# A change to a kernel

A Trainium2 kernel in raw Bass. Each change is traced through the code before it is run; then its result is given, and at the end why.

## The inputs

From the reference program:

~~~python
D_MODEL = 2048
BATCH = 1
SEQ = 256
DEPTH = 1
CTX_LEN = 256
GRID_W = 64
POOL_W = 1024
POOL_WINDOWS = (2, 4, 8, 16)
POOL_GROUP = POOL_W // len(POOL_WINDOWS)
GDN_HEADS = 8
GDN_DK = 128
GDN_DV = 128
GDN_W = GDN_HEADS * GDN_DV
CONV_W = 4
CONV_LEFT = 2
CHUNK = 64
D_FF = 5632
N_MOD = 9
EPS = 1e-6
COL_QKV = POOL_W
COL_Z = COL_QKV + 3 * GDN_W
COL_BA = COL_Z + GDN_W
IN_COLS = COL_BA + 4 * GDN_HEADS
kernel_name = "hybrid_pool_gdn_macaron_dit_block"
_drawn_inputs = setup_inputs
def setup_inputs(seed: int = 0) -> dict:
    key = jax.random.key(seed)
    ks = jax.random.split(key, 20)
    f32 = jnp.float32
    D = D_MODEL
    nrm = lambda k, s, sc: jax.random.normal(k, s, f32) * sc
    dt = jnp.exp(jax.random.uniform(ks[9], (DEPTH, 2, GDN_HEADS), f32, np.log(1e-3), np.log(1e-1)))
    return {
        "x": nrm(ks[0], (BATCH, SEQ, D), 1.0),
        "c": nrm(ks[1], (BATCH, D), 1.0),
        "ctx": nrm(ks[2], (BATCH, CTX_LEN, D), 1.0),
        "c_ctx": nrm(ks[3], (D,), 1.0),
        "w_ada": nrm(ks[4], (DEPTH, D, N_MOD * D), 0.3 * D ** -0.5),
        "b_ada": nrm(ks[5], (DEPTH, N_MOD * D), 0.01),
        "norm_g": 1.0 + nrm(ks[6], (DEPTH, 3, D), 0.05),
        "w_in": nrm(ks[7], (DEPTH, D, IN_COLS), D ** -0.5),
        "conv_w": nrm(ks[8], (DEPTH, CONV_W, 3 * GDN_W), CONV_W ** -0.5),
        "a_log": jnp.log(jax.random.uniform(ks[10], (DEPTH, 2, GDN_HEADS), f32, 1.0, 16.0)),
        "dt_bias": dt + jnp.log(-jnp.expm1(-dt)),
        "o_norm_g": 1.0 + nrm(ks[11], (DEPTH, GDN_DV), 0.05),
        "w_pool": nrm(ks[12], (DEPTH, len(POOL_WINDOWS), POOL_GROUP, POOL_GROUP), POOL_GROUP ** -0.5),
        "pool_scale": 1.0 + nrm(ks[13], (DEPTH, POOL_W), 0.1),
        "w_out": nrm(ks[14], (DEPTH, D, D), D ** -0.5),
        "ffn_w_in": nrm(ks[15], (DEPTH, 2, D, 2 * D_FF), D ** -0.5),
        "ffn_w_out": nrm(ks[16], (DEPTH, 2, D_FF, D), D_FF ** -0.5),
        "final_g": 1.0 + nrm(ks[17], (D,), 0.05),
    }
def setup_inputs(seed=0):
    import zlib
    import numpy as np
    out = dict(_drawn_inputs(seed))
    spreads = {}
    factors = {'ctx': 5.425,
     'c_ctx': 8.0,
     'b_ada': 8.0,
     'norm_g': 6.74,
     'a_log': 4.65,
     'dt_bias': 2.745,
     'o_norm_g': 8.0,
     'pool_scale': 6.762}
    for name, (base, spread) in spreads.items():
        noise = np.random.default_rng([zlib.crc32(name.encode()), seed]).standard_normal(out[name].shape)
        drawn = base * np.exp(spread * noise) if base else spread * noise
        out[name] = __import__('jax').numpy.asarray(drawn.astype(out[name].dtype))
    for name, factor in factors.items():
        out[name] = (out[name] * factor).astype(out[name].dtype)
    return out
~~~

## The kernel

This version passes the check below. Parts that the changes do not touch are left out, as marked.

~~~python
from contextlib import ExitStack
import numpy as np
import concourse.bass as bass
from concourse import mybir
F32 = mybir.dt.float32
F32R = mybir.dt.float32r
ALU = mybir.AluOpType
ACT = mybir.ActivationFunctionType
ds = bass.ds
P = 128
D = 2048
KT = D // P
SEQ = 256
NTOK = 2 * SEQ
# ... lines 15 to 27 left out
EPS = 1e-6
TILE_K = 2
# ... lines 30 to 32 left out
HL = 4
AHEAD = HL - 1
K_TILES = KT // TILE_K
# ... lines 36 to 45 left out
GROUPS = D_FF // (GROUP_FF * P)
PAIRS = GROUP_FF // 2
N_OUT = D // TILE_N
OUT_TILES = GROUP_FF // TILE_K
UP_TILES = PAIRS * K_TILES
GROUP_TILES = UP_TILES + N_OUT * OUT_TILES
# ... lines 52 to 55 left out
LAST = GROUPS - 1
assert PIECE_FROM + PIECE_BOTH + PIECE_ONE == LAST
T_FFN1 = 0
T_HEADS = T_FFN1 + GROUPS * GROUP_TILES
T_POOL = T_HEADS + HEADS * K_TILES
T_WOUT = T_POOL + POOL_W // TILE_N * K_TILES
T_FFN2 = T_WOUT + 2 * KT
T_END = T_FFN2 + GROUPS * GROUP_TILES
def transfers(t):
# ... lines 65 to 68 left out
    base = T_FFN1 if t < T_HEADS else T_FFN2
# ... lines 70 to 88 left out
BLK = 32
# ... lines 90 to 107 left out
C_ONE = C_SEL + 2
C_POSR = C_ONE + 1
C_POSC = C_POSR + 8 * (SEQ // GRID_W)
C_IDENT = C_POSC + 8 * GRID_W
# ... lines 112 to 118 left out
        both = np.concatenate([np.sin(e), np.cos(e)], axis=-1).astype(np.float32)
# ... lines 120 to 159 left out
def build(nc, xT, ctxT, cols_in, ada_in_w, masks_in, pools_in, w_out_t, w_ada, w_in, a_log, dt_bias,
# ... lines 161 to 172 left out
    with es:
# ... lines 174 to 179 left out
        ps = es.enter_context(nc.psum_tensor("ps", [P, 8, 512], F32))
# ... lines 181 to 203 left out
        n_ms = sb("n_ms", [P, 4])
# ... lines 205 to 207 left out
        ones = cols[:, C_ONE:C_ONE + 1]
        sel = cols[:, C_SEL:C_SEL + 2]
        cols_c = cols[:, C_CONV:C_CONV + 105]
        with ExitStack() as st:
# ... lines 212 to 214 left out
            ub, sq = sg, hf
            rb = sg[:, 0, 0:SEQ]
# ... lines 217 to 233 left out
        with ExitStack() as mix:
# ... lines 235 to 243 left out
            XL = sb("XL", [P, BLK, BLK], stack=mix)
# ... lines 245 to 283 left out
                S = sb("S", [P, 2, P], stack=two)
# ... lines 285 to 296 left out
        ada_used, arow_set, mini_done, cols_set = (
            sem("ada_used"), sem("arow_set"), sem("mini_done"), sem("cols_set"))
# ... lines 299 to 302 left out
        sq_done, nacc_done, stat_pe, ms_done, rstd_done, rb_done = (
            sem("sq_done"), sem("nacc_done"), sem("stat_pe"), sem("ms_done"), sem("rstd_done"), sem("rb_done"))
# ... lines 305 to 308 left out
        gated = [sem(f"gated{i}") for i in range(3)]
        down_done = [sem(f"down_done{i}") for i in range(2)]
        fin_done, fin_pool, fin_scaled, rb_set, out_done = (
            sem("fin_done"), sem("fin_pool"), sem("fin_scaled"), sem("rb_set"), sem("out_done"))
# ... lines 313 to 348 left out
        NT = (NTOK, SEQ)
        def tiles(r, per, t):
            return r * per + (t + 1)
        def loads(r, per, t):
            before = lambda n: 16 * sum(map(transfers, range(n % RAW, n + 1, RAW)))
            if isinstance(r, int) and r == 0:
                return before(t)
            return r * (before(t + per) - before(t)) + before(t)
        def bc(ap, n):
            return ap.unsqueeze(1).broadcast_to([P, n, ap.shape[-1]])
        def col(kind, q, d, h):
            return gp[:, kind, q, d * HEADS + h:d * HEADS + h + 1]
        def steps(r, s, i):
            return r * (2 * KT) + ((s - PIECE_FROM) * 2 * KT + 2 * i + 4)
        def gates(f, r, s, n):
            return r * PER_DOWN[f] + ((s + 1) * PER_DOWN[f] + n * NB[f])
        @block.sync
        def _(sp):
            sp.sem_inc(lo_done, RAW)
            sp.sem_inc(tile_used, HL)
            for i in range(3):
                sp.sem_inc(gated[i], PER_DOWN[i])
# ... lines 371 to 390 left out
            def group_loads(f, r, s, base):
                for j in range(UP_TILES):
                    load(r, GROUP_TILES, base + j, up_source(f, r, s, *divmod(j, K_TILES)))
                for j in range(N_OUT * OUT_TILES):
                    load(r, GROUP_TILES, base + UP_TILES + j, down_source(f, r, s, *divmod(j, OUT_TILES)))
# ... lines 396 to 418 left out
            for t in range(13, 2 * GROUP_TILES):
# ... lines 420 to 423 left out
            with sp.Fori(0, GROUPS - 2) as r:
                group_loads(0, r, 2, 2 * GROUP_TILES)
# ... lines 426 to 447 left out
            def gate_rows(h):
# ... lines 449 to 453 left out
                sp.dma_start(gcb[:], rows[h:h + 1].broadcast_to([P, 2, NTOK])).then_inc(HS["gcb_in"], 16)
# ... lines 455 to 503 left out
            for h in range(HEADS + 2):
                for k in range(K_TILES):
                    if h < HEADS:
                        load(0, 0, T_HEADS + h * K_TILES + k,
# ... lines 508 to 552 left out
            with sp.Fori(0, GROUPS) as g:
                group_loads(1, g, 0, T_FFN2)
            for k, n, made in ((5, 4, fin_done), (0, 5, fin_pool), (9, 4, fin_done), (13, 3, fin_done)):
                sp.wait_ge(made, n if made is fin_pool else k + n - FIN_POOL)
# ... lines 557 to 559 left out
        def _(pe):
            mm, turn = nc.tensor.matmul, nc.tensor.transpose
            def product(out, ah, al, bh, bl, first, last):
                mm(out, ah, bh, start=first, stop=False)
                mm(out, ah, bl, start=False, stop=False)
                return mm(out, al, bh, start=False, stop=last)
            def ada_quarter(q, bank, buf, arrived, count):
                pe.wait_ge(arrived, count)
                for c_ in range(KT // ADA_Q):
                    n = mm(ps[32 * c_:32 * (c_ + 1), bank, 0:ADA_W], cpad[:, ADA_Q * q + c_, :], buf[:, c_, :],
                           start=(q == 0), stop=(q == ADA_Q - 1))
                n.then_inc(ada_used, 1)
            def ada_columns(i, bank):
# ... lines 573 to 575 left out
                for b in range(2):
                    n = mm(ps[:, bank, 2 * b:2 * b + 2], arow[:, i % 2, b * P:(b + 1) * P], sel,
                           start=True, stop=True)
# ... lines 579 to 590 stand in the diff
                    i = mm(ps[:, bank, t * P:(t + 1) * P], n_rstd[:, t:t + 1].broadcast_to([P, P]), ident,
                           start=True, stop=True)
                i.then_inc(rb_done, 1)
            def reduce(b):
                for m in range(4 * b, 4 * b + 4):
                    s, c_ = divmod(m, PB)
                    i = mm(ps[:, 7, m:m + 1], acc[:, s, c_ * P:(c_ + 1) * P], ones, start=True, stop=True)
                return i
            def up_tile(f, r, t, p, k):
                pe.wait_ge(lo_done, tiles(r, GROUP_TILES, t) + RAW)
# ... lines 601 to 607 left out
            def down_block(f, r, t, n, ht_h, ht_l, ready=None):
# ... lines 609 to 619 left out
                if n == 0:
                    for k in range(OUT_TILES):
                        if ready is not None:
                            pe.wait_ge(F[f]["h_ready"], ready(k))
                        pe.wait_ge(lo_done, tiles(r, GROUP_TILES, t + k) + RAW)
# ... lines 625 to 627 left out
                else:
                    pe.wait_ge(lo_done, tiles(r, GROUP_TILES, t + OUT_TILES - 1) + RAW)
# ... lines 630 to 632 left out
            def first_groups():
                pe.wait_ge(cpad_set, 2)
                for i in range(ADA_SS):
# ... lines 636 to 643 left out
                    if i == 4:
                        norm(0, NTOK, 7)
                    k = FIRST_TILES.get(i)
                    if k is not None:
# ... lines 648 to 672 left out
                for g, (ht_h, ht_l) in enumerate(((hth, htl), (hth1, htl1))):
                    for n in range(N_OUT):
                        if g == 0 and n < 2:
                            pe.wait_ge(F[0]["hf_done"], 2 * GROUP_FF - 2 + 2 * n)
                        elif n < 2:
                            pe.wait_ge(gated[0], gates(0, 0, g - 1, n + 3))
                        else:
                            pe.wait_ge(gated[0], gates(0, 0, g, n - 1))
                        down_block(0, 0, 2 * UP_TILES + (g * N_OUT + n) * OUT_TILES, n, ht_h, ht_l,
                                   lambda k: (g + 1) * GROUP_FF)
            def group(f, r, s, base, x_base=None, reduced=False):
                for p in range(PAIRS):
                    pe.wait_ge(gated[f], gates(f, r, s - 1, 3 + p))
                    if p == 1 and reduced:
                        pe.wait_ge(red_out, r + (s - PIECE_FROM))
                    for k in range(K_TILES):
                        if x_base is not None and p == 0:
                            pe.wait_ge(x_ready, x_base + 2 * k + 2)
                        up_tile(f, r, base + p * K_TILES + k, p, k)
                        if reduced and p == 0 and 1 <= k <= 4:
                            if k == 1:
                                pe.wait_ge(acc_done, steps(r, s - 1, KT))
                                pe.wait_ge(gated[f], gates(f, r, s - 1, 4))
                            i = reduce(k - 1)
                            if k == 4:
                                i.then_inc(red_pe, 1)
                for n in range(N_OUT):
                    if n < 2:
                        pe.wait_ge(F[f]["hf_done"], r * GROUP_FF + (s * GROUP_FF + 2 * (n + 1)))
                    else:
                        pe.wait_ge(gated[f], gates(f, r, s, n - 1))
                    down_block(f, r, base + UP_TILES + n * OUT_TILES, n, hth, htl,
                               (lambda k: r * GROUP_FF + (s * GROUP_FF + TILE_K * (k + 1))) if n == 0 else None)
# ... lines 706 to 715 left out
            def out_heads(d, heads):
                t = T_WOUT + KT + d
                if heads[0] == 0:
                    pe.wait_ge(lo_done, tiles(0, 0, t) + RAW)
                    pe.wait_ge(gated[2], PER_DOWN[2] + (KT - 1 if d == 0 else KT if d < 4 else KT + d - 3))
# ... lines 721 to 727 left out
            def token_tile(n, k):
# ... lines 729 to 736 left out
                for a in range(TILE_K):
                    kk = TILE_K * k + a
                    w = slice(a * TILE_N, (a + 1) * TILE_N)
                    for q in range(SEQ // P):
                        x_ = slice(q * P, (q + 1) * P)
# ... lines 742 to 746 left out
            def head_tile(h, k):
                t = T_HEADS + h * K_TILES + k
                first, last = k == 0 and h, k == K_TILES - 1
                pe.wait_ge(lo_done, tiles(0, 0, t) + RAW)
                def part(q, a):
                    kk, nt = TILE_K * k + a, (SEQ, NTOK, NTOK, SEQ)[q]
# ... lines 753 to 927 left out
            def scan(h, fill):
# ... lines 929 to 935 left out
                for s in range(4):
                    if s:
# ... lines 938 to 940 left out
                        for d in range(2):
                            q = SCAN[d][s]
                            i = mm(blk(4 + 2 * d, 0), s_khT[:, sl, q, :], S[:, d, :], start=True, stop=True)
                            if s >= 2:
                                if s == 3:
                                    wait("o_set", 3 + d)
                                i = mm(blk(5 + 2 * d, 0), s_q[:, sl, q * P:(q + 1) * P], S[:, d, :],
# ... lines 948 to 959 left out
                    for d in range(2):
# ... lines 961 to 966 left out
                        done(mm(blk(4 + 2 * d, 1), FI[:, sl, 4 * d + q, :], rhs, start=True, stop=True), "pe_vn")
# ... lines 968 to 977 left out
                    for d in range(2):
                        q = SCAN[d][s]
                        wait("vn_set", 2 * s + d + 1)
                        if s < 3:
                            done(mm(blk(4 + 2 * d, 2), s_kd[:, sl, 3 * d + s, :], vn[:, d, :],
                                    start=True, stop=True), "pe_kv")
                        if s >= 2:
                            wait("o_set", 4 * (s - 2) + d + 1)
                            done(mm(blk(5 + 2 * d, 1), s_aq[:, sl, 2 * d + q, :], vn[:, d, :],
# ... lines 987 to 991 left out
            def pool_means(g):
# ... lines 993 to 997 left out
                for c_ in range(2):
                    for q in range(2):
                        i = mm(ps[:, MEAN_BANK[g], c_ * SEQ:(c_ + 1) * SEQ], u[:, g, q, c_ * P:(c_ + 1) * P],
                               pg[:, q, g, :], start=(q == 0), stop=(q == 1))
                i.then_inc(pool_pe, 1)
            def pool_linear(g):
# ... lines 1004 to 1006 left out
                for c_ in range(2):
                    for q in range(2):
                        i = mm(ps[:, LINEAR_BANK[g], c_ * SEQ:(c_ + 1) * SEQ], wp[:, g, q, c_ * P:(c_ + 1) * P],
                               u[:, g, q, :], start=(q == 0), stop=(q == 1))
                i.then_inc(pool_pe2, 1)
            def fill_item(n):
# ... lines 1013 to 1017 left out
                else:
# ... lines 1019 to 1021 left out
                    elif half == 0:
                        pe.wait_ge(gated[2], PER_DOWN[2] + d - 1)
                    out_half(d, 0, half)
            first_groups()
# ... lines 1026 to 1032 stand in the diff
                head_tile(0, k)
                decay_tile(k)
            for h in range(HEADS - 1):
                prep(h, lambda k: head_tile(h + 1, k))
# ... lines 1037 to 1050 left out
            out_heads(1, range(HEADS - 1))
            turn_out(HEADS - 1)
            out_heads(2, range(HEADS - 1))
            for d in range(3):
# ... lines 1055 to 1064 stand in the diff
            def split(r, per, t):
                if t >= T_END:
                    return
                act.wait_ge(raw_in[t % RAW], loads(r, per, t))
                act.wait_ge(tile_used, tiles(r, per, t))
                nc.scalar.copy(wh[:, t % HL, :], raw[:, t % RAW, :]).then_inc(hi_done, 1)
            def start():
                act.dma_start(cols[:], cols_in).then_inc(cols_ready, 16)
                for b in range(2):
                    k = slice(8 * b, 8 * b + 8)
                    act.dma_start(h_lat[:, k, :], xT[:, k, :]).then_inc(x_in[b], 16)
# ... lines 1076 to 1085 stand in the diff
                     (adac[:, 0, 3 * KT:4 * KT],))
            def high(n, k):
                act.wait_ge(v_done, KT * n + k + 1)
# ... lines 1089 to 1092 left out
            def load_piece(r, s, i, width):
                act.wait_ge(acc_done, steps(r, s, i - 1))
                if width == 1:
                    src = w_ada_v[:, i, ds(r * HALF + (3 * D + (s - PIECE_FROM) * HALF), HALF)]
                    act.dma_start(abuf[:, i % 2, 0, :], src).then_inc(abuf_in[i % 2], 16)
                else:
                    off = 5 * D + (s - PIECE_FROM - PIECE_BOTH) * 2 * HALF
                    src = w_ada_v[:, i, ds(r * (2 * HALF) + off, 2 * HALF)]
                    act.dma_start(abuf[:, i % 2].rearrange("p s n -> p (s n)"), src).then_inc(abuf_in[i % 2], 16)
            def hidden(f, r, s, last, p, ht_h):
                m = F[f]
                nt = NT[f]
                act.wait_ge(tile_used, last + HL)
                for b in range(2):
                    fn(sg[:, b, 0:nt], ps[:, 4 * p + b, 0:nt], ACT.Silu).then_inc(m["silu_done"], 1)
# ... lines 1108 to 1116 stand in the diff
                    if j in (K_TILES - 1, 2 * K_TILES - 1):
                        hidden(f, r, s, tiles(r, GROUP_TILES, base + j), j // K_TILES, hth)
                    if early is not None and j == 10:
                        early()
                    if closing is not None and j >= UP_TILES and j % OUT_TILES == 0:
                        closing((j - UP_TILES) // OUT_TILES)
            def decay_weights():
                act.wait_ge(red_out, PIECE_BOTH + PIECE_ONE)
                act.dma_start(wba[:], w_in_v[:, :, COL_BA:COL_BA + N_BA]).then_inc(ba_in, 16)
# ... lines 1126 to 1134 stand in the diff
                ba = ps[:, 7, 0:4 * N_BA].rearrange("p (t n) -> p t n", t=4)
                fn(gp[:, BETA], ba[:, :, 0:16], ACT.Sigmoid).then_inc(prep_act, 1)
                fn(rowc[:, 1, :], rowc[:, 1, :], ACT.Exp).then_inc(prep_act, 1)
# ... lines 1138 to 1154 left out
            def evacuate(h):
# ... lines 1156 to 1161 left out
                act.wait_ge(tile_used, T_HEADS + (h + 1) * K_TILES + HL)
# ... lines 1163 to 1165 left out
            def prep(h, t0):
# ... lines 1167 to 1171 left out
                split(0, 0, t0 + AHEAD)
                wait("conv", CONV_W)
                done(fn(kT[:], kT[:], ACT.Silu), "act_in")
                split(0, 0, t0 + 1 + AHEAD)
                if h == 0:
                    decay_prep()
                split(0, 0, t0 + 2 + AHEAD)
# ... lines 1179 to 1187 left out
                split(0, 0, t0 + 3 + AHEAD)
# ... lines 1189 to 1200 left out
                split(0, 0, t0 + 4 + AHEAD)
# ... lines 1202 to 1206 left out
                if h == 0:
                    split(0, 0, t0 + 5 + AHEAD)
# ... lines 1209 to 1211 left out
                if h:
                    split(0, 0, t0 + 5 + AHEAD)
                split(0, 0, t0 + 6 + AHEAD)
                split(0, 0, t0 + 7 + AHEAD)
# ... lines 1216 to 1281 left out
            def fill_item(n):
# ... lines 1283 to 1293 left out
                if 8 <= n < 8 + 2 * KT and n % 2 == 0:
                    split(0, 0, T_WOUT + (n - 8) // 2 + AHEAD)
# ... lines 1296 to 1298 left out
            for k in range(8):
                square(0, k, 2)
            act.wait_ge(h_set, 2)
            act.wait_ge(x_in[3], 16)
            for k in range(8, KT):
                square(0, k, 2)
            for t in range(AHEAD):
                split(0, 0, t)
            for t in range(2 * GROUP_TILES):
# ... lines 1308 to 1310 left out
                split(0, 0, t + AHEAD)
# ... lines 1312 to 1314 left out
            with act.Fori(0, PIECE_BOTH) as r:
                group(0, r, PIECE_FROM, PIECE_FROM * GROUP_TILES, width=1)
            with act.Fori(0, PIECE_ONE) as r:
# ... lines 1318 to 1328 stand in the diff
            act.dma_start(mk[:], masks_in.rearrange("p (m n) -> p m n", n=P)).then_inc(mk_in, 16)
            for h in range(HEADS):
                evacuate(h)
                prep(h, T_HEADS + (h + 1) * K_TILES)
# ... lines 1333 to 1335 left out
            for k in range(K_TILES):
                split(0, 0, T_POOL + K_TILES + k + AHEAD)
# ... lines 1338 to 1352 left out
            for k in range(KT):
                split(0, 0, T_WOUT + KT + k + AHEAD)
                if k:
                    squares(2, 2, 1, (k - 1,))
            squares(2, 2, 1, (KT - 1,))
# ... lines 1358 to 1364 stand in the diff
            group(1, 0, LAST, T_FFN2 + LAST * GROUP_TILES, closing=lambda b: squares(3, 1, 1, range(4 * b, 4 * b + 4)))
            for k in range(FIN_POOL):
                fn(h_ctx[:, k, :], h_lat[:, k, :], ACT.Copy, scale=cols[:, C_FG + k:C_FG + k + 1]
                   ).then_inc(fin_scaled, 1)
        @block.vector
        def _(dve):
            V = nc.vector
            tt, ts, stt = V.tensor_tensor, V.tensor_scalar, V.scalar_tensor_tensor
            def split(r, per, t):
                if t >= T_END:
                    return
                dve.wait_ge(hi_done, tiles(r, per, t))
                tt(wl[:, t % HL, :], raw[:, t % RAW, :], wh[:, t % HL, :].bitcast(F32), ALU.subtract
                   ).then_inc(lo_done, 1)
            def start():
                V.memset(cpad[:], 0.0).then_inc(zeroed, 1)
                dve.wait_ge(zeroed, 1)
                dve.wait_ge(c_silu, 1)
                for s in range(2):
                    V.tensor_copy(cpad[:, :, s], cT[:, KT * s:KT * (s + 1)]).then_inc(cpad_set, 1)
                ts(b1[:], cols[:, C_B + KT:C_B + 2 * KT], 1.0, None, ALU.add).then_inc(cpad_set, 1)
                dve.wait_ge(cpad_set, 3)
            def ada_row(i, bank):
# ... lines 1388 to 1390 left out
                V.tensor_copy(arow[:, i % 2, :], ps[:, bank, 0:ADA_W]).then_inc(arow_set, 1)
            def first_columns(i):
                dve.wait_ge(mini_done, i + 1)
                ts(shift_c[:, :, i], ps[:, 6, 0:2], cols[:, C_B + i:C_B + i + 1], None, ALU.add)
                ts(scale_c[:, 0:2, i], ps[:, 6, 2:4], b1[:, i:i + 1], cols[:, C_G + i:C_G + i + 1],
                   ALU.add, ALU.mult).then_inc(cols_set, 1)
            def gate_columns(j, bank):
                dve.wait_ge(mini_done, ADA_SS + j + 1)
                for b in range(2):
                    k = 2 * j + b
                    i = ts(gate_c[:, :, k], ps[:, bank, 2 * b:2 * b + 2],
# ... lines 1402 to 1409 stand in the diff
            def scaled(n, k, bank):
                if k == 0:
                    dve.wait_ge(rb_done, n + 1)
                if k >= 2:
                    dve.wait_ge(x_ready, KT * n + k - 1)
                for s, c in enumerate(SCALE[n]):
                    c_ = slice(s * SEQ, (s + 1) * SEQ)
                    i = stt(ub[:, k % 2, c_], (h_lat, h_ctx)[s][:, k, :], scale_c[:, c, k:k + 1],
                            ps[:, bank, c_], ALU.mult, ALU.mult)
                i.then_inc(v_done, 1)
            def low(n, k):
                dve.wait_ge(xh_done, KT * n + k + 1)
                for s in range(len(SCALE[n])):
                    c_ = slice(s * SEQ, (s + 1) * SEQ)
                    i = stt(XLO[n // 2][:, k, c_], ub[:, k % 2, c_], SHIFT[n][s][:, k:k + 1],
                            XH[n // 2][:, k, c_].bitcast(F32),
                            ALU.add, ALU.subtract)
                i.then_inc(x_ready, 1)
            def normed(n, nt, bank, between):
                mean_square(n, nt, bank)
                for k in range(KT):
                    scaled(n, k, bank)
                    if k:
                        low(n, k - 1)
                        if k % 2 == 0:
# ... lines 1435 to 1440 stand in the diff
                    off = (s - PIECE_FROM - 1) * PB
                    cols_ = slice(off, off + PB) if isinstance(r, int) else ds(r * PB + off, PB)
                    i = V.tensor_copy(adac[:, :, cols_], ps[:, 7, 0:2 * PB].rearrange("p (s b) -> p s b", b=PB))
                else:
                    off = 2 * KT + (s - PIECE_FROM - PIECE_BOTH - 1) * 2 * PB
                    cols_ = slice(off, off + 2 * PB) if isinstance(r, int) else ds(r * (2 * PB) + off, 2 * PB)
                    i = V.tensor_copy(adac[:, 0, cols_], ps[:, 7, 0:2 * PB])
                i.then_inc(red_out, 1)
            def piece(r, s, i, width):
# ... lines 1450 to 1452 left out
                for b in range(2):
                    k = i if width == 2 else KT * b + i
                    c_ = cT[:, k:k + 1]
                    src = abuf[:, i % 2, b if width == 2 else 0, :]
                    if i == 0:
                        n = ts(acc[:, b, :], src, c_, None, ALU.mult)
                    else:
                        n = stt(acc[:, b, :], src, c_, acc[:, b, :], ALU.mult, ALU.add)
                    n.then_inc(acc_done, 1)
            def modulations():
                dve.wait_ge(red_out, PIECE_BOTH + PIECE_ONE)
                b_ = C_B + 3 * KT
                tt(adac[:, 0, :], adac[:, 0, :], cols[:, b_:b_ + MOD_COLS], ALU.add).then_inc(bias_done, 1)
                tt(adac[:, 1, 0:2 * KT], adac[:, 1, 0:2 * KT], cols[:, b_:b_ + 2 * KT], ALU.add).then_inc(bias_done, 1)
                dve.wait_ge(bias_done, 2)
                for n, s, m, g in ((2, 0, KT, 1), (3, 1, KT, 1), (4, 0, 4 * KT, 2)):
                    stt(scale_c[:, n, :], adac[:, s, m:m + KT], 1.0, cols[:, C_G + g * KT:C_G + (g + 1) * KT],
                        ALU.add, ALU.mult)
                ts(gate8[:], adac[:, 0, 5 * KT:6 * KT], 0.5, None, ALU.mult).then_inc(scale_done, 1)
                dve.wait_ge(scale_done, 1)
            def hidden(f, r, s, p, ht_h, ht_l):
                m = F[f]
                nt = NT[f]
                n = s * GROUP_FF + 2 * p + 1
                for b in range(2):
                    dve.wait_ge(m["silu_done"], r * GROUP_FF + (n + b))
                    tt(hf[:, b, 0:nt], sg[:, b, 0:nt], ps[:, 4 * p + 2 + b, 0:nt], ALU.mult
                       ).then_inc(m["hf_done"], 1)
                for b in range(2):
                    dve.wait_ge(m["hh_done"], r * GROUP_FF + (n + b))
                    tt(ht_l[:, 2 * p + b, 0:nt], hf[:, b, 0:nt], ht_h[:, 2 * p + b, 0:nt].bitcast(F32),
                       ALU.subtract).then_inc(m["h_ready"], 1)
            GATE = ((gate_c[:, 0], gate_c[:, 1]), (gate8,), (adac[:, 0, 2 * KT:3 * KT],))
            def gate_out(f, r, s, n, used):
                dve.wait_ge(gated[f], gates(f, r, s - 1, n + 1))
# ... lines 1488 to 1493 left out
            def add_block(f, k, bank):
                for s_, g in enumerate(GATE[f]):
                    h_ = (h_lat, h_ctx)[s_][:, k, :]
                    stt(h_, ps[:, bank, s_ * SEQ:(s_ + 1) * SEQ], g[:, k:k + 1], h_,
                        ALU.mult, ALU.add).then_inc(gated[f], 1)
# ... lines 1499 to 1507 stand in the diff
                    if width and 5 <= j < 5 + KT:
                        piece(r, s, j - 5, width)
                    if j == 5 and then is not None:
                        then()
                    if j == 13 and late is not None:
                        late()
                    if j in (K_TILES - 1, 2 * K_TILES - 1):
                        hidden(f, r, s, j // K_TILES, hth, htl)
                    elif j >= UP_TILES and j % OUT_TILES == 0:
                        gate_out(f, r, s, (j - UP_TILES) // OUT_TILES, tiles(r, GROUP_TILES, base + j + 1))
            def decay_turn():
                dve.wait_ge(ba_done, 1)
                V.tensor_copy(baT[:], ps[0:N_BA, 4, :]).then_inc(bat_set, 1)
            def decay_prep():
# ... lines 1522 to 1530 left out
                link(tt(xg, ba[:, :, 16:32], bc(rowc[:, 0, :], 4), ALU.add))
                link(stt(e, xg, -1.0, xg, ALU.mult, ALU.max))
                dve.wait_ge(prep_act, 3)
                link(ts(r_, e, 2.0, None, ALU.add))
                link(V.reciprocal(r_, r_))
                link(tt(e, e, r_, ALU.mult))
                link(tt(s2, e, e, ALU.mult))
                link(ts(q_, s2, 1.0 / 15, None, ALU.mult))
                for o_ in (13, 11, 9, 7, 5, 3):
                    link(stt(q_, q_, 1.0 / o_, s2, ALU.add, ALU.mult))
                link(stt(q_, q_, 1.0, e, ALU.add, ALU.mult))
                link(ts(m, xg, 0.0, None, ALU.max))
                link(stt(q_, q_, 2.0, m, ALU.mult, ALU.add))
                link(stt(gp[:, G], q_, -1.0, bc(rowc[:, 1, :], 4), ALU.mult, ALU.mult))
                assert n[0] == PREP_G
            def decay_sums():
                dve.wait_ge(prep_pe, 1)
                sums = ps[:, 6, 0:128].rearrange("p (t n) -> p t n", t=4)
                V.tensor_copy(gp[:, GC], sums[:, :, 0:16]).then_inc(prep_dve, 1)
                dve.wait_ge(prep_dve, PREP_G + 1)
                tt(gp[:, EKD], sums[:, :, 16:32], gp[:, GC], ALU.subtract).then_inc(prep_dve, 1)
            def decay_rest():
                dve.wait_ge(prep_act, 6)
                stt(gp[:, NBEG], gp[:, BETA], -1.0, gp[:, EG], ALU.mult, ALU.mult).then_inc(prep_dve, 1)
# ... lines 1555 to 1557 left out
            def evacuate(h):
# ... lines 1559 to 1561 left out
                done(V.tensor_copy(pq[:, CONV_LEFT:CONV_LEFT + SEQ], ps[:, 0, 0:SEQ]), "evac_dve")
            def conv(h, n):
# ... lines 1564 to 1578 left out
                for j in range(CONV_W):
                    c = 24 * j + HEADS * c_ + h
                    tap = cols_c[:, c:c + 1]
                    src = buf[:, j:j + SEQ] if buf is pq else buf[:, :, j:j + SEQ]
                    if j == 0:
                        i = ts(dst[:], src, tap, None, ALU.mult)
                    else:
                        wait("conv", CONV_W * n + j)
                        i = stt(dst[:], src, tap, dst[:], ALU.mult, ALU.add)
# ... lines 1588 to 1654 left out
            def clear_blocks(h):
# ... lines 1656 to 1659 left out
                for t in (FI[:, 0], FI[:, 1], GI[:]):
                    V.memset(t, 0.0).then_inc(zeroed, 1)
# ... lines 1662 to 1756 left out
            def fill_item(n):
                if 1 <= n <= 8 and POOL_ITEMS[n - 1][0]:
                    g = POOL_ITEMS[n - 1][1]
                    dve.wait_ge(yp_hi, 2 * (g + 1))
                    for c_ in range(2):
                        k = 2 * g + c_
                        stt(yl[:, k, :], ps[:, LINEAR_BANK[g], c_ * SEQ:(c_ + 1) * SEQ], cols_c[:, 96 + k:97 + k],
                            yh[:, k, :].bitcast(F32), ALU.mult, ALU.subtract).then_inc(yp_lo, 1)
                if 8 <= n < 8 + 2 * KT and n % 2 == 0:
                    d = (n - 8) // 2
                    split(0, 0, T_WOUT + d + AHEAD)
# ... lines 1768 to 1774 left out
            for i in range(ADA_SS):
# ... lines 1776 to 1778 left out
                if i == 3:
                    for t in range(AHEAD):
                        split(0, 0, t)
                if i == 4:
                    mean_square(0, NTOK, 7)
# ... lines 1784 to 1791 left out
                if i in FIRST_TILES:
                    split(0, 0, FIRST_TILES[i] + AHEAD)
# ... lines 1794 to 1798 left out
            for t in range(K_TILES - 1, 2 * GROUP_TILES):
                split(0, 0, t + AHEAD)
# ... lines 1801 to 1816 left out
                    gate_out(0, 0, g, n, t + 2)
            group(0, 0, 2, 2 * GROUP_TILES, width=1)
            with dve.Fori(0, 3) as r:
                group(0, r, 3, 3 * GROUP_TILES, evac=True, width=1)
# ... lines 1821 to 1828 stand in the diff
                i = V.memset(b_, 0.0)
            i.then_inc(zeroed, 1)
            dve.wait_ge(zeroed, 2)
            for h in range(HEADS):
                evacuate(h)
                prep(h, T_HEADS + (h + 1) * K_TILES)
            for k in range(K_TILES):
                split(0, 0, T_POOL + K_TILES + k + AHEAD)
# ... lines 1837 to 1845 left out
            out_gate(HEADS - 1)
            out_low(HEADS - 1)
            for k in range(KT):
# ... lines 1849 to 1862 stand in the diff
                    ALU.mult, ALU.mult).then_inc(fin_done, 1)
        @block.gpsimd
        def _(pool):
            tt = nc.gpsimd.tensor_tensor
            def norm(n, nt):
                for k in range(1, KT - 2):
                    pool.wait_ge(sq_done, KT * n + k + 1)
                    if k == 1:
                        i = tt(nacc[:, 0:nt], sq[:, 0, 0:nt], sq[:, 1, 0:nt], ALU.add)
                    else:
# ... lines 1873 to 1879 stand in the diff
            def prep(h):
                pool.wait_ge(HS["ss_sb"], at("ss_sb", h, 1))
                power(rs[:], ssb[:], 4, "rs_set")
# ... lines 1883 to 1886 left out
                for d in range(2):
                    for s in range(3):
                        q = SCAN[d][s]
                        i = tt(kd[:, 3 * d + s, :], kh[:, q, :], col(EKD, q, d, h).broadcast_to([P, P]), ALU.mult)
# ... lines 1891 to 1912 left out
            def lanes(b, part):
# ... lines 1914 to 1924 left out
                for j in range(lo, hi):
                    rows, width = BLK - 1 - j, j + 1
                    if j:
                        pool.wait_ge(lane_step, n + 2 * j)
                    t = tm[:, 0:rows * width].rearrange("p (i c) -> p i c", c=width)
                    tt(t, LT[:, j, j + 1:BLK].unsqueeze(2).broadcast_to([P, rows, width]),
                       XL[:, j, 0:width].unsqueeze(1).broadcast_to([P, rows, width]), ALU.mult
                       ).then_inc(lane_step, 1)
                    pool.wait_ge(lane_step, n + 2 * j + 1)
                    x_ = XL[:, j + 1:BLK, 0:width]
                    tt(x_, x_, t, ALU.subtract).then_inc(lane_step, 1)
# ... lines 1936 to 1947 left out
            for b in range(2):
                pool.wait_ge(x_in[b], 16)
                lat = h_lat[:, 8 * b:8 * b + 8, :].rearrange("p k (r c) -> p k r c", c=wide)
                if b == 0:
                    add = cols[:, C_POSR:C_POSC].rearrange("p (k r) -> p k r", r=rows).unsqueeze(3)
                else:
                    add = cols[:, C_POSC:C_IDENT].rearrange("p (k c) -> p k c", c=wide).unsqueeze(2)
                tt(lat, lat, add.broadcast_to([P, 8, rows, wide]), ALU.add).then_inc(h_set, 1)
            norm(0, NTOK)
            norm(1, NTOK)
# ... lines 1958 to 1975 left out
            pool.wait_ge(rb_set, 1)
            for k in range(FIN_POOL):
                tt(h_ctx[:, k, :], h_ctx[:, k, :], rb, ALU.mult).then_inc(fin_pool, 1)
# ... lines 1979 to 1993 left out
~~~

## The check

Each version is built for the chip and then run in the instruction-level simulator with its race detector on. The run must end, and the outputs must be finite and agree with the reference within bounds. A version can fail by a data race, a semaphore race, a deadlock, NaN or inf, wrong values, a read of memory that it has not written, or a refusal by the build. The simulator fills memory that was never written with NaN and refuses most reads of bytes that still belong to an earlier tile.

## Change 1, to the kernel above

~~~diff
--- before.py
+++ after.py
@@ -579,12 +579,15 @@
                 n.then_inc(mini_done, 1)
             def norm(n, nt, bank):
                 pe.wait_ge(nacc_done, (KT - 3) * (n + 1))
-                pe.wait_ge(sq_done, KT * (n + 1))
+                pe.wait_ge(sq_done, KT * (n + 1) - 1)
                 for t in range(nt // P):
                     x_ = slice(t * P, (t + 1) * P)
                     mm(ps[:, bank, t:t + 1], nacc[:, x_], ones, start=True, stop=False)
-                    mm(ps[:, bank, t:t + 1], sq[:, 0, x_], ones, start=False, stop=False)
-                    i = mm(ps[:, bank, t:t + 1], sq[:, 1, x_], ones, start=False, stop=True)
+                    i = mm(ps[:, bank, t:t + 1], sq[:, 0, x_], ones, start=False, stop=True)
+                i.then_inc(stat_pe, 1)
+                pe.wait_ge(sq_done, KT * (n + 1))
+                for t in range(nt // P):
+                    i = mm(ps[:, bank - 1, t:t + 1], sq[:, 1, t * P:(t + 1) * P], ones, start=True, stop=True)
                 i.then_inc(stat_pe, 1)
                 pe.wait_ge(rstd_done, n + 1)
                 for t in range(nt // P):
@@ -1026,7 +1029,7 @@
             group(0, 0, 2, 2 * GROUP_TILES)
             with pe.Fori(0, GROUPS - 3) as r:
                 group(0, r, 3, 3 * GROUP_TILES, reduced=True)
-            norm(1, NTOK, 7)
+            norm(1, NTOK, 6)
             pe.wait_ge(ba_split, 1)
             for k in range(K_TILES):
                 pe.wait_ge(x_ready, KT + 2 * k + 2)
@@ -1055,10 +1058,10 @@
                 out_heads(d, range(HEADS - 1, HEADS))
             for d in range(3, KT):
                 out_heads(d, range(HEADS))
-            norm(2, SEQ, 4)
+            norm(2, SEQ, 5)
             with pe.Fori(0, GROUPS) as g:
                 group(1, g, 0, T_FFN2, x_base=2 * KT)
-            norm(3, SEQ, 4)
+            norm(3, SEQ, 5)
         @block.scalar
         def _(act):
             fn = nc.scalar.activation
@@ -1076,10 +1079,12 @@
                     act.dma_start(h_ctx[:, k, :], ctxT[:, k, :]).then_inc(x_in[2 + b], 16)
                 act.wait_ge(cols_ready, 16)
                 fn(cT[:], cols[:, C_C:C_C + 2 * KT], ACT.Silu).then_inc(c_silu, 1)
-            def square(n, k, streams):
+            def square(n, k, streams, final=None):
                 if k >= 2:
                     act.wait_ge(nacc_done, (KT - 3) * n + max(1, k - 2))
                 for s in range(streams):
+                    if final is not None:
+                        final(s)
                     i = fn(sq[:, k % 2, s * SEQ:(s + 1) * SEQ], (h_lat, h_ctx)[s][:, k, :], ACT.Square)
                 i.then_inc(sq_done, 1)
             SHIFT = ((shift_c[:, 0], shift_c[:, 1]), (adac[:, 0, 0:KT], adac[:, 1, 0:KT]),
@@ -1108,9 +1113,9 @@
                 for b in range(2):
                     act.wait_ge(m["hf_done"], r * GROUP_FF + (s * GROUP_FF + 2 * p + b + 1))
                     nc.scalar.copy(ht_h[:, 2 * p + b, 0:nt], hf[:, b, 0:nt]).then_inc(m["hh_done"], 1)
-            def group(f, r, s, base, width=0, closing=None, early=None, begun=0):
+            def group(f, r, s, base, width=0, closing=None, early=None, begun=0, left=0):
                 for j in range(GROUP_TILES):
-                    if j >= begun:
+                    if begun <= j < GROUP_TILES - left:
                         split(r, GROUP_TILES, base + j + AHEAD)
                     if width and 3 <= j < 3 + KT:
                         load_piece(r, s, j - 3, width)
@@ -1126,9 +1131,9 @@
                 act.wait_ge(ba_in, 16)
                 nc.scalar.copy(wbah[:], wba[:]).then_inc(ba_hi, 1)
             def squares(n, f, streams, blocks):
+                last = gates(f, 0, LAST if f < 2 else 1, 0)
                 for k in blocks:
-                    act.wait_ge(gated[f], gates(f, 0, LAST if f < 2 else 1, 0) + (k + 1) * streams)
-                    square(n, k, streams)
+                    square(n, k, streams, lambda s: act.wait_ge(gated[f], last + k * streams + s + 1))
             def decay_prep():
                 act.wait_ge(prep_dve, 1)
                 act.wait_ge(rowc_in, 32)
@@ -1318,11 +1323,12 @@
                 s = PIECE_FROM + PIECE_BOTH
                 group(0, r, s, s * GROUP_TILES, width=2)
             group(0, 0, LAST, LAST * GROUP_TILES, closing=lambda b: squares(1, 0, 2, range(4 * b, 4 * b + 4)),
-                  early=decay_weights)
+                  early=decay_weights, left=1)
             for k in range(K_TILES):
                 high(1, 2 * k)
                 high(1, 2 * k + 1)
-                split(0, 0, T_HEADS + k + AHEAD)
+                split(0, 0, T_HEADS + k + AHEAD - 1)
+            split(0, 0, T_HEADS + K_TILES + AHEAD - 1)
             act.wait_ge(x_ready, 2 * KT)
             act.dma_start(rowc[:, 0, :], dt_bias.rearrange("l d h -> l (d h)").broadcast_to([P, 16])).then_inc(rowc_in, 16)
             act.dma_start(rowc[:, 1, :], a_log.rearrange("l d h -> l (d h)").broadcast_to([P, 16])).then_inc(rowc_in, 16)
@@ -1358,7 +1364,9 @@
             for k in range(K_TILES):
                 high(2, 2 * k)
                 high(2, 2 * k + 1)
-                split(0, 0, T_FFN2 + k + AHEAD)
+                if k:
+                    split(0, 0, T_FFN2 + k + AHEAD - 1)
+            split(0, 0, T_FFN2 + K_TILES + AHEAD - 1)
             group(1, 0, 0, T_FFN2, begun=K_TILES)
             with act.Fori(0, GROUPS - 2) as r:
                 group(1, r, 1, T_FFN2 + GROUP_TILES)
@@ -1402,8 +1410,12 @@
                            cols[:, C_B + 2 * KT + k:C_B + 2 * KT + k + 1], 0.5, ALU.add, ALU.mult)
                 i.then_inc(cols_set, 1)
             def mean_square(n, nt, bank):
-                dve.wait_ge(stat_pe, n + 1)
-                ts(n_ms[:, 0:nt // P], ps[:, bank, 0:nt // P], 1.0 / D, EPS, ALU.mult, ALU.add).then_inc(ms_done, 1)
+                m = n_ms[:, 0:nt // P]
+                dve.wait_ge(stat_pe, 2 * n + 1)
+                ts(m, ps[:, bank, 0:nt // P], 1.0 / D, EPS, ALU.mult, ALU.add).then_inc(ms_done, 1)
+                dve.wait_ge(ms_done, 2 * n + 1)
+                dve.wait_ge(stat_pe, 2 * n + 2)
+                stt(m, ps[:, bank - 1, 0:nt // P], 1.0 / D, m, ALU.mult, ALU.add).then_inc(ms_done, 1)
             SCALE = ((0, 1), (2, 3), (4,))
             SHIFT = ((shift_c[:, 0], shift_c[:, 1]), (adac[:, 0, 0:KT], adac[:, 1, 0:KT]),
                      (adac[:, 0, 3 * KT:4 * KT],))
@@ -1435,6 +1447,7 @@
                             between(k // 2 - 1)
                 low(n, KT - 1)
                 between(KT // 2 - 1)
+                between(KT // 2)
             def reduced(r, s):
                 dve.wait_ge(red_pe, r + (s - PIECE_FROM))
                 if s <= PIECE_FROM + PIECE_BOTH:
@@ -1499,9 +1512,9 @@
             def decay_weights():
                 dve.wait_ge(ba_hi, 1)
                 tt(wbal[:], wba[:], wbah[:].bitcast(F32), ALU.subtract).then_inc(ba_split, 1)
-            def group(f, r, s, base, evac=False, width=0, then=None, late=None, begun=0):
+            def group(f, r, s, base, evac=False, width=0, then=None, late=None, begun=0, left=0):
                 for j in range(GROUP_TILES):
-                    if j >= begun:
+                    if begun <= j < GROUP_TILES - left:
                         split(r, GROUP_TILES, base + j + AHEAD)
                     if j == 5 and evac:
                         reduced(r, s)
@@ -1821,8 +1834,8 @@
             group(0, 0, 6, 6 * GROUP_TILES, evac=True, width=2)
             with dve.Fori(0, 3) as r:
                 group(0, r, 7, 7 * GROUP_TILES, evac=True, width=2)
-            group(0, 0, LAST, LAST * GROUP_TILES, evac=True, then=modulations, late=decay_weights)
-            normed(1, NTOK, 7, lambda k: split(0, 0, T_HEADS + k + AHEAD))
+            group(0, 0, LAST, LAST * GROUP_TILES, evac=True, then=modulations, late=decay_weights, left=1)
+            normed(1, NTOK, 6, lambda m: split(0, 0, T_HEADS + m + AHEAD - 1))
             dve.wait_ge(x_ready, 2 * KT)
             for b_ in (pq[:, 0:CONV_LEFT], pq[:, CONV_LEFT + SEQ:], pk[:, :, 0:CONV_LEFT],
                        pk[:, :, CONV_LEFT + SEQ:], pv[:, :, 0:CONV_LEFT], pv[:, :, CONV_LEFT + SEQ:]):
@@ -1849,14 +1862,14 @@
                 split(0, 0, T_WOUT + KT + k + AHEAD)
                 dve.wait_ge(tile_used, T_WOUT + KT + k + 1 + HL)
                 add_block(2, k, k % 4)
-            normed(2, SEQ, 4, lambda k: split(0, 0, T_FFN2 + k + AHEAD))
+            normed(2, SEQ, 5, lambda m: split(0, 0, T_FFN2 + m + AHEAD - 1) if m else None)
             group(1, 0, 0, T_FFN2, begun=K_TILES)
             with dve.Fori(0, GROUPS - 2) as r:
                 group(1, r, 1, T_FFN2 + GROUP_TILES)
             group(1, 0, LAST, T_FFN2 + LAST * GROUP_TILES)
-            mean_square(3, SEQ, 4)
+            mean_square(3, SEQ, 5)
             dve.wait_ge(rb_done, 4)
-            V.tensor_copy(rb, ps[:, 4, 0:SEQ]).then_inc(rb_set, 1)
+            V.tensor_copy(rb, ps[:, 5, 0:SEQ]).then_inc(rb_set, 1)
             dve.wait_ge(rb_set, 1)
             for k in range(FIN_POOL, KT):
                 stt(h_ctx[:, k, :], h_lat[:, k, :], cols[:, C_FG + k:C_FG + k + 1], rb,
@@ -1873,7 +1886,7 @@
                         pool.wait_ge(nacc_done, (KT - 3) * n + k - 1)
                         i = tt(nacc[:, 0:nt], nacc[:, 0:nt], sq[:, k % 2, 0:nt], ALU.add)
                     i.then_inc(nacc_done, 1)
-                pool.wait_ge(ms_done, n + 1)
+                pool.wait_ge(ms_done, 2 * n + 2)
                 tt(n_rstd[:, 0:nt // P], n_ms[:, 0:nt // P], mhalf[:, 0:nt // P], ALU.pow).then_inc(rstd_done, 1)
             def power(dst, src, n, name):
                 tt(dst, src, mhalf[:, 0:n], ALU.pow).then_inc(HS[name], 1)
~~~

### Trace

1. The diff in order.
- PE `norm`: the statistics split in two. nacc and `sq[:, 0]` go to `bank`; `sq[:, 1]` goes to `bank - 1`. `stat_pe` gets two increments per norm.
- Calls: norm 1 moves from bank 7 to 6, norms 2 and 3 from 4 to 5. `norm(0, NTOK, 7)` is not in the diff, so its second part uses bank 6.
- ACT `square` takes `final(s)`, a wait per stream, used by `squares`.
- ACT and DVE `group` take `left`. The splits around norms 1 and 2 shift by one tile, and `normed` calls `between(KT // 2)`.
- DVE `mean_square`: two instructions, two `ms_done` increments.
- The rb copy reads bank 5. Pool waits for `ms_done` 2n+2.

2. Counts. For n=0, `stat_pe` reaches 1, then 2. DVE waits for 1, increments `ms_done` to 1, waits for `ms_done` 1 and `stat_pe` 2, then makes it 2. Pool waits for 2. For n=3 the values are 7 and 8 on both semaphores. `rstd_done` stays at n+1. The extra `ms_done` wait also covers the DVE read-after-write of `m`, for which the drain is not a fence according to the Trainium skill's VectorE page.

3. Arithmetic. The first instruction gives A/D + EPS, the second B/D + m, which is the same mean. `stt` has one PSUM input, one SBUF input and an fp32 SBUF output, so it is legal. Each PSUM group is closed before the next column's `start=True`, so the cleared bits harm no open sum.

4. Does `sq_done` 16n+15 suffice for nacc and slot 0? Pool runs k=1..13 and makes 13 increments, so nacc covers 0..13. Square 14 lies in slot 0 and is the 15th increment. Square 15 goes to slot 1 after `nacc_done` 13, when slot 1's k=13 has been consumed. Both operands are settled.

5. Per-stream waits. `add_block(0, k, ...)` increments for latent, then context. For k=12, stream 0 needs last+25 and stream 1 last+26; those are exactly the additions to `h_lat[12]` and `h_ctx[12]`. With one stream the value is last+k+1, unchanged. The `nacc_done` wait comes first, but Pool needs only earlier squares, so no cycle arises.

6. Splits around norm 1. With GROUP_TILES=24 (GROUP_FF=4, as the gate counts imply), `left=1` drops tile T_HEADS+2. ACT then makes +2..+9 in its loop and +10 after it. DVE's m=0..8 makes +2..+10. DVE at m=0 (k=2) needs ACT's hi for +2, which follows `high(1,1)`, which needs only the second `scaled`. At m=4 the split of +6 needs T_HEADS+2 consumed, hence x_ready KT+6, while low(9) has already been issued. The last, m=8, follows `low(15)` and needs ACT's final split. No deadlock there.

7. Splits around norm 2. The preceding loop ends with T_WOUT+KT+15+3 = T_FFN2+2. ACT k=1..7 gives +3..+9, then +10; DVE m=1..8 gives +3..+10. `group(..., begun=8)` resumes at +11. No tile is missed or doubled.

8. Banks of norm 1. The gate waits imply that down blocks alternate banks 0-3 and 4-7, four row blocks each; the address lines themselves are left out. Then k=12..15 lie in 4..7. Square 14 implies that k=14, bank 6, has been read, so stage one may write 6 while DVE still reads 7. Stage two writes bank 5 after square 15. The rb write to bank 6 waits for `rstd_done`, behind DVE's two reads. Decay uses 4, 7 and later 6, and `sums` in 6 follow the turn of `baT`, which DVE makes after its `x_ready` 2*KT wait. This placement holds.

9. Banks of norms 2 and 3. `add_block(2, k, k % 4)` reads 0-3, so 4 and 5 are apart from it. Group 1's p=0 uses 0-3 and needs every `x_ready` before p=1 reaches 4-7, so rb in bank 5 has been read by then. For norm 3, banks 5 and 4 hold k=13 and k=12, already added when square 14 ended. The rb copy matches bank 5.

10. Norm 0. Who else uses bank 6, columns 0:4? `first_columns(i)` waits for `mini_done` i+1 and reads `ps[:, 6, 0:2]` and `ps[:, 6, 2:4]`. `ada_columns` wrote those columns (2b:2b+2) and incremented `mini_done`. Norm 0 runs at i=4 inside that loop and, with nt=512, writes `ps[:, 6, 0:1]` to `ps[:, 6, 3:4]`: exactly the same four columns. The old norm wrote bank 7 only.

11. Is norm 0's write ordered after DVE's latest read of bank 6? The printed waits before it in `norm` are `nacc_done` 13 (Pool), `sq_done` 15 and `sq_done` 16 (ACT). Norm 0's squares come from DMA arrivals and `h_set`, with Pool feeding `nacc_done`; none depends on `cols_set` or on DVE's `first_columns`. A `cols_set` wait ahead of the next `ada_columns` would protect only the previous columns: after it PE itself writes new ones, whose reader is again pending. With columns 3 just written, `mini_done` is 4, DVE reads twice, and PE may already overwrite them with B sums.

12. Could left-out lines close this? The loop's opening and the waits of `ada_columns` are not printed, so a `cols_set` wait directly before norm 0 is conceivable. The old code did not need one there, since bank 7 was apart from the columns, and the diff adds none. DVE's in-order queue puts `mean_square(0)` after earlier reads, but PE writes before `mean_square` runs, so this does not help. Besides overlapping bytes, the Trainium skill's PSUM page treats a TensorE write beside a VectorE read of one bank and quadrant as a collision.

13. Weighing. Counts, splits, arithmetic and the later norms close. The open place is norm 0's new write to bank 6 against `first_columns`, with no printed edge. It would come first in the run, early in `first_groups`, and would be reported as a race before any wrong scale shows at the output. The forecast is a data race, with a remainder for an unseen wait in the loop's opening.

Verdict before the run: it fails with a data race (chance of passing: 35 in 100).

### Result

The version failed with a data race.

~~~text
PsumBankConflict: PSUM bank conflict (core 0): DVE READ(ps) and the earlier PE WRITE(ps) both use PSUM bank 6, partitions 0-31, and nothing orders them: the earlier instruction is PE instruction #100 and engine DVE is only synchronized with PE instructions through #88.
Prior Instruction I-1761 :  PE Matmult out=[dt.float32@ps_set+3075:[[4096, 128], [1, 1]]] in=[dt.float32@cols_set+347:[[1020, 128], [1, 1]], dt.float32@hf_set+896:[[1024, 128], [1, 128]]] start_tensor_calc=True stop_tensor_calc=True tile_size=(128, 128) tile_position=(0, 0)  update:S[stat_pe]++1
Current Instruction I-12330 : DVE TensorScalarPtr wait:S[mini_done]>=4 out=[dt.float32@shift_c_set+3:[[32, 128], [16, 2]]] in=[dt.float32@ps_set+3072:[[4096, 128], [1, 2]], dt.float32@cols_set+35:[[1020, 128], [1, 1]]] op0=AluOpType.add reverse0=False op1=AluOpType.bypass reverse1=False apply_transpose=False is_tensor_scalar_addr=False is_scalar_tensor_tensor=False is_tensor_tensor_scan=False negate_second_output=False 
~~~

## Trying a fix

Steps 10 and 11 of the trace already found this. PE #100 is norm 0's fourth `sq[:, 1]` product, offset 3075 in bank 6; DVE, synchronized through #88, runs `first_columns(3)` on `mini_done` 4. A repair must put its `cols_set` increment, the fourth, before stage two.

~~~diff
--- before.py
+++ after.py
@@ -587,4 +587,6 @@
                 i.then_inc(stat_pe, 1)
                 pe.wait_ge(sq_done, KT * (n + 1))
+                if n == 0:
+                    pe.wait_ge(cols_set, 4)
                 for t in range(nt // P):
                     i = mm(ps[:, bank - 1, t:t + 1], sq[:, 1, t * P:(t + 1) * P], ones, start=True, stop=True)
~~~

`cols_set` 4 follows both reads of `first_columns(3)`. DVE would be synchronized through #100 had it run `mean_square(0)` first, so the reads precede it and the wait should not deadlock. The fifth increment needs `mini_done` 5, which PE makes after the norm, so the count is ordered. Remaining risks are another bank conflict in left-out lines, around norms 1 to 3, or in the shifted splits. Chance of passing: 85 in 100.

The patched version passed the check.

The run confirms that norm 0 may use bank 6 once `cols_set` is 4; the patched version was not run on a chip. That DVE reaches `first_columns(3)` before `mean_square(0)`, and that PE makes `mini_done` 5 only after the norm, rested on the message and on left-out lines; the run ended and passed, which agrees with both. The patch cures the fault and keeps every bank of the change. It gives up one overlap: PE's second stage of norm 0 no longer runs beside `first_columns(3)`. "A repair must put its `cols_set` increment" before stage two is too strong: a bank that nobody else uses at that point would also do.

## Why change 1 failed

The deciding rule is in the message and in the Trainium skill's PSUM page: two engines on one bank and quadrant must be ordered. Before the change, all three sums of norm 0 went to bank 7, away from the columns, so no wait was needed. A chip could be harmed, depending on timing (not run). It could raise `PSUM_COLLISION`, and the t=0 to t=3 writes could also replace the products before DVE reads them.

The trace in hindsight. The forecast was right. Steps 10 and 11 decided it, and they hold. Step 12 left open a `cols_set` wait in unprinted lines; the message settles that nothing ordered the pair. Step 6's GROUP_TILES of 24, step 8's bank layout of the down blocks and the place of `decay_turn`, and step 9's banks for k=12 and k=13 rested on left-out lines. The patched version keeps the banks of all four norms and the shifted splits, so under the simulator those places hold.

To carry over. When a helper starts writing `bank - 1` as well as `bank`, list for every call, including calls the diff leaves alone, who else reads or writes the new bank at that point and what orders PE's write and that access, one after the other.
